# A change to a kernel

A Trainium2 kernel in raw Bass for eight cores. Each change is traced through the code before it is run; then its result is given, and at the end why.

## The inputs

From the reference program:

~~~python
D_MODEL = 1024
BATCH = 8
SEQ = 2048
DEPTH = 2
CHUNK = 64
N_MIXERS = 2
N_LAYERS_A = (DEPTH + 1) // 2
N_LAYERS_B = DEPTH // 2
RMS_EPS = 1e-6
GLA_HEADS = 4
KEY_DIM = D_MODEL // 2
VALUE_DIM = D_MODEL
HEAD_K = KEY_DIM // GLA_HEADS
HEAD_V = VALUE_DIM // GLA_HEADS
GATE_RANK = 16
GATE_NORMALIZER = 16.0
PROJ_A = 2 * KEY_DIM + 2 * VALUE_DIM + GATE_RANK
SPLITS_A = (KEY_DIM, 2 * KEY_DIM, 2 * KEY_DIM + VALUE_DIM, 2 * KEY_DIM + 2 * VALUE_DIM)
CONV_DIM = D_MODEL
CONV_WIDTH = 3
D_FF = 2816
FFN_CONV_WIDTH = 3
kernel_name = 'hybrid_gla_shortconv_convffn_trunk'
def setup_inputs(seed: int = 0) -> dict:
    key = jax.random.key(seed)
    ks = jax.random.split(key, 20)
    nrm = jax.random.normal
    f32 = jnp.float32
    d = D_MODEL
    return {
        'x': nrm(ks[0], (BATCH, SEQ, d), f32),
        'a_norm': 1.0 + 0.05 * nrm(ks[1], (N_LAYERS_A, d), f32),
        'a_w_in': nrm(ks[2], (N_LAYERS_A, d, PROJ_A), f32) * d ** -0.5,
        'a_w_gate_up': nrm(ks[3], (N_LAYERS_A, GATE_RANK, KEY_DIM), f32) * GATE_RANK ** -0.5,
        'a_b_gate': 0.1 * nrm(ks[4], (N_LAYERS_A, KEY_DIM), f32),
        'a_gn': 1.0 + 0.05 * nrm(ks[5], (N_LAYERS_A, VALUE_DIM), f32),
        'a_w_out': nrm(ks[6], (N_LAYERS_A, VALUE_DIM, d), f32) * VALUE_DIM ** -0.5,
        'b_norm': 1.0 + 0.05 * nrm(ks[7], (N_LAYERS_B, d), f32),
        'b_w_in': nrm(ks[8], (N_LAYERS_B, d, 3 * CONV_DIM), f32) * d ** -0.5,
        'b_conv': nrm(ks[9], (N_LAYERS_B, CONV_WIDTH, CONV_DIM), f32) * CONV_WIDTH ** -0.5,
        'b_w_out': nrm(ks[10], (N_LAYERS_B, CONV_DIM, d), f32) * CONV_DIM ** -0.5,
        'f_norm': 1.0 + 0.05 * nrm(ks[11], (DEPTH, d), f32),
        'f_w_up': nrm(ks[12], (DEPTH, d, 2 * D_FF), f32) * d ** -0.5,
        'f_conv': nrm(ks[13], (DEPTH, FFN_CONV_WIDTH, D_FF), f32) * FFN_CONV_WIDTH ** -0.5,
        'f_w_down': nrm(ks[14], (DEPTH, D_FF, d), f32) * D_FF ** -0.5,
        'final_norm': 1.0 + 0.05 * nrm(ks[15], (d,), f32),
    }
~~~

## The kernel

This version passes the check below. Parts that the changes do not touch are left out, as marked.

~~~python
from contextlib import ExitStack
import numpy as np
import concourse.bass as bass
import concourse.mybir as mybir
from concourse.bass_utils import run_bass_kernel_spmd
F32 = mybir.dt.float32
BF16 = mybir.dt.bfloat16
AF = mybir.ActivationFunctionType
ALU = mybir.AluOpType
D = 1024
T = 2048
NCORES = 8
KC = 8
DFF = 2816
NJ = 22
EPS = 1e-6
HEADS = 4
DK = 128
DV = 256
CH = 64
PROJ_A = 3088
NSLOT = 16
VC = {}
_c = 0
for _name, _n in [("a_gn", 8), ("b_conv0", 8), ("b_conv1", 8), ("b_conv2", 8),
                  ("f_conv00", 22), ("f_conv01", 22), ("f_conv02", 22),
                  ("f_conv10", 22), ("f_conv11", 22), ("f_conv12", 22)]:
    VC[_name] = _c
    _c += _n
NV = _c
NCONST = 128 + 128 + 2
GNORM = {"a_norm": 0, "f_norm0": 1, "b_norm": 2, "f_norm1": 3, "final_norm": 4}
NTT = T // 128
class Tok:
    __slots__ = ("sem", "val")
    def __init__(self, sem, val):
        self.sem = sem
        self.val = val
class Buf:
    __slots__ = ("name", "w", "r")
    def __init__(self, name=""):
        self.name = name
        self.w = None
        self.r = {}
class Q:
    def __init__(self, nc, eng, name, is_pe=False):
        self.eng = eng
        self.sem = nc.alloc_semaphore("q_" + name)
        self.n = 0
        self.seen = {}
        self.is_pe = is_pe
        self.name = name
    def wait(self, tok):
        if tok is None:
            return
        if self.seen.get(tok.sem, 0) >= tok.val:
            return
        self.eng.wait_ge(tok.sem, tok.val)
        self.seen[tok.sem] = tok.val
    def deps(self, reads, writes):
        for b in reads:
            self.wait(b.w)
        for b in writes:
            if b.w is not None and not (self.is_pe and b.w.sem is self.sem):
                self.wait(b.w)
            for s, t in b.r.items():
                if s is self.sem:
                    continue
                self.wait(t)
    def done(self, ins, reads, writes):
        self.n += 1
        ins.then_inc(self.sem, 1)
        tok = Tok(self.sem, self.n)
        for b in reads:
            b.r[self.sem] = tok
        for b in writes:
            b.w = tok
            b.r = {}
        return tok
    def op(self, reads, writes, fn):
        self.deps(reads, writes)
        return self.done(fn(), reads, writes)
class DmaQ:
    def __init__(self, nc, eng, name, nsem):
        self.eng = eng
        self.sems = [nc.alloc_semaphore("d_%s%d" % (name, i)) for i in range(nsem)]
        self.cnt = [0] * nsem
        self.i = 0
        self.seen = {}
    def wait(self, tok):
        if tok is None:
            return
        if self.seen.get(tok.sem, 0) >= tok.val:
            return
        self.eng.wait_ge(tok.sem, tok.val)
        self.seen[tok.sem] = tok.val
    def dma(self, out, in_, reads, writes, extra_waits=()):
# ... lines 98 to 101 left out
        for b in writes:
            self.wait(b.w)
            for t in b.r.values():
                self.wait(t)
        k = self.i % len(self.sems)
        self.i += 1
        self.cnt[k] += 16
# ... lines 109 to 118 left out
    def __init__(self, ap, buf, slots):
        self.ap = ap
        self.buf = buf
        self.slots = slots
class Ring:
    def __init__(self, nc, dq, nslot):
        self.nc = nc
        self.dq = dq
        self.nslot = nslot
        self.t = nc.alloc_sbuf_tensor("wring", [128, nslot * 1024], BF16)
        self.bufs = [Buf("ring%d" % i) for i in range(nslot)]
        self.head = 0
    def align(self):
        half = self.nslot // 2
        if self.head % half:
            self.head = (self.head // half + 1) * half
        if self.head >= self.nslot:
            self.head = 0
    def load(self, src, nparts, shape_free):
        nel = int(np.prod(shape_free))
        ns = (nel + 1023) // 1024
        assert ns <= self.nslot
        if self.head + ns > self.nslot:
            self.head = 0
        s0 = self.head
        self.head += ns
        slots = self.bufs[s0:s0 + ns]
        flat = self.t[0:nparts, s0 * 1024: s0 * 1024 + nel]
        if len(shape_free) == 2:
            dst = flat.rearrange("p (a b) -> p a b", b=shape_free[1])
        else:
            dst = flat
        self.dq.dma(dst, src, [], slots)
        return WBlock(dst, slots, slots)
class Prog:
    def __init__(self):
        nc = bass.Bass("TRN2", target_bir_lowering=False)
        self.nc = nc
        dt = nc.dram_tensor
        self.x = dt("x", [T, D], F32, kind="ExternalInput").ap()
        self.vecs_d = dt("vecs", [128, NV], F32, kind="ExternalInput").ap()
        self.consts_d = dt("consts", [128, NCONST], F32, kind="ExternalInput").ap()
        self.gam_d = dt("gam", [5, D], F32, kind="ExternalInput").ap()
        self.a_w_in = dt("a_w_in", [D, PROJ_A], F32, kind="ExternalInput").ap()
        self.a_wgu = dt("a_wgu", [17, 512], F32, kind="ExternalInput").ap()
        self.a_w_out = dt("a_w_out", [D, D], F32, kind="ExternalInput").ap()
        self.b_w_in = dt("b_w_in", [D, 3 * D], F32, kind="ExternalInput").ap()
        self.b_w_out = dt("b_w_out", [D, D], F32, kind="ExternalInput").ap()
        self.f_w_up = dt("f_w_up", [2, D, 2 * DFF], F32, kind="ExternalInput").ap()
        self.f_w_down = dt("f_w_down", [2, DFF, D], F32, kind="ExternalInput").ap()
        self.out = dt("out", [T, D], F32, kind="ExternalOutput").ap()
        self.pe = Q(nc, nc.tensor, "pe", is_pe=True)
        self.act = Q(nc, nc.scalar, "act")
        self.dve = Q(nc, nc.vector, "dve")
        self.gp = Q(nc, nc.gpsimd, "gp")
        self.sp = DmaQ(nc, nc.sync, "sp", 24)
        self.spo = DmaQ(nc, nc.sync, "spo", NTT)
        self.pool = DmaQ(nc, nc.gpsimd, "pool", NSLOT)
        self.ring = Ring(nc, self.pool, NSLOT)
        self.X = nc.alloc_sbuf_tensor("X", [128, NTT, D], F32)
        self.bX = [[Buf("X%d_%d" % (i, n)) for n in range(2)] for i in range(NTT)]
        self.vecs = nc.alloc_sbuf_tensor("vecs_sb", [128, NV], F32)
        self.consts = nc.alloc_sbuf_tensor("consts_sb", [128, NCONST], F32)
        self.identb = nc.alloc_sbuf_tensor("identb", [128, 128], BF16)
        self.onesV = nc.alloc_sbuf_tensor("onesV", [128, 128], BF16)
        self.bconst = Buf("const")
        self.cst = nc.alloc_sbuf_tensor("cst", [128, 2], F32)
        self.GB = [nc.alloc_sbuf_tensor("gamma%d" % i, [128, D], F32) for i in range(2)]
        self.bGB = [Buf("gb0"), Buf("gb1")]
        self.SS = nc.alloc_sbuf_tensor("ss", [128, 2], F32)
        self.RST = nc.alloc_sbuf_tensor("rst", [128, 2], F32)
        self.SQJ = nc.alloc_sbuf_tensor("sqj", [128, D], BF16)
        self.XTM = [nc.alloc_sbuf_tensor("xtm%d" % i, [128, D], BF16) for i in range(2)]
        self.bSS = [Buf("ss0"), Buf("ss1")]
        self.bRST = [Buf("rst0"), Buf("rst1")]
        self.bSQJ = Buf("sqj")
        self.bXTM = [Buf("xtm0"), Buf("xtm1")]
        self.nnorm = 0
        self.PS = nc.alloc_psum_tensor("PS", [128, 8, 512], F32)
        self.bPS = [Buf("ps%d" % i) for i in range(8)]
        self.bank_age = list(range(8))
        self.bank_clock = 8
        self.bank_set = tuple(range(8))
        self.ident = self.consts[:, 0:128]
        self.M1 = self.consts[:, 128:256]
        self.M2 = self.consts[:, 256:258]
        self.build()
    def sbt(self, name, shape, dtype):
        self._uid = self._uid + 1
        return self.nc.sbuf_tensor("%s_u%d" % (name, self._uid), shape, dtype)
    _uid = 0
    def bank(self, n=1):
        best = min(self.bank_set[::n], key=lambda b: max(self.bank_age[b:b + n]))
        for b in range(best, best + n):
            self.bank_age[b] = self.bank_clock
            self.bank_clock += 1
        return best
    def vcol(self, name, j=0):
        c = VC[name] + j
        return self.vecs[:, c:c + 1]
    def barrier(self):
        qs = [self.pe, self.act, self.dve]
        for q in qs:
            for p in qs + [self.gp]:
                if p is not q and p.n > 0:
                    q.wait(Tok(p.sem, p.n))
    def evac_alt(self, idx):
        return self.act if idx % 2 == 0 else self.dve
    def copy_on(self, q, out, in_, reads, writes):
        if q is self.act:
            return q.op(reads, writes, lambda: self.nc.scalar.copy(out, in_))
        return q.op(reads, writes, lambda: self.nc.vector.tensor_copy(out, in_))
    def load_gamma(self, name):
        g = GNORM[name] % 2
        self.sp.dma(self.GB[g][:], self.gam_d[GNORM[name]:GNORM[name] + 1, :].to_broadcast([128, D]),
                    [], [self.bGB[g]])
    def build(self):
        nc = self.nc
        xv = self.x.rearrange("(i p) d -> i p d", p=128)
        self.sp.dma(self.consts[:], self.consts_d, [], [self.bconst])
        self.sp.dma(self.vecs[:], self.vecs_d, [], [self.bconst])
        self.load_gamma("a_norm")
        for i in range(NTT):
            self.sp.dma(self.X[:, i, :], xv[i], [], self.bX[i])
        self.load_gamma("f_norm0")
        self.dve.op([], [self.bconst], lambda: nc.vector.memset(self.onesV[:], 1.0 / DV))
        self.dve.op([], [self.bconst], lambda: nc.vector.memset(self.cst[:, 0:1], EPS))
        self.dve.op([], [self.bconst], lambda: nc.vector.memset(self.cst[:, 1:2], 1.0))
        self.dve.op([self.bconst], [self.bconst], lambda: nc.vector.tensor_copy(self.identb[:], self.ident))
        self.gla()
        with ExitStack() as eso:
            self.XN = eso.enter_context(self.sbt("xn_shared", [128, KC, T], BF16))
            self.bXN = [Buf("xn") for _ in range(NTT)]
            self.out_toks = []
            for i in range(NTT):
                self.norm_tile("f_norm0", i, self.XN, self.bXN, i)
            self.load_gamma("b_norm")
            self.ffn(0, lambda i: self.norm_tile("b_norm", i, self.XN, self.bXN, i))
            self.load_gamma("f_norm1")
            self.sconv(lambda i: self.norm_tile("f_norm1", i, self.XN, self.bXN, i))
            self.load_gamma("final_norm")
            self.ffn(1, self.final_tile)
            for t in self.out_toks:
                self.sp.wait(t)
            for t in self.out_toks[-1:]:
                self.pe.wait(t)
    def rstd_tile(self, i):
        nc = self.nc
        s = self.nnorm % 2
        self.nnorm += 1
        self.act.op(self.bX[i], [self.bSQJ, self.bSS[s]], lambda: nc.scalar.activation(
            self.SQJ[:], self.X[:, i, :], AF.Square, accum_out=self.SS[:, s:s + 1]))
        self.act.op([self.bSS[s], self.bconst], [self.bRST[s]], lambda: nc.scalar.activation(
            self.RST[:, s:s + 1], self.SS[:, s:s + 1], AF.Ln, bias=self.cst[:, 0:1], scale=1.0 / D))
        self.act.op([self.bRST[s]], [self.bRST[s]], lambda: nc.scalar.activation(
            self.RST[:, s:s + 1], self.RST[:, s:s + 1], AF.Exp, scale=-0.5))
        return s
    def norm_tile(self, gname, i, XN, bXN, t):
        nc = self.nc
        g = GNORM[gname] % 2
        s = self.rstd_tile(i)
        self.dve.op(self.bX[i] + [self.bRST[s], self.bGB[g]], [self.bXTM[s]], lambda: nc.vector.scalar_tensor_tensor(
            self.XTM[s][:], self.X[:, i, :], self.RST[:, s:s + 1], self.GB[g][:], ALU.mult, ALU.mult))
        b = self.bank()
        pt = self.PS[:, b, :].bitcast(BF16).rearrange("p (k t) -> p k t", t=128)
        def tr():
            ins = None
            for kc in range(KC):
                ins = nc.tensor.transpose(pt[:, kc, :], self.XTM[s][:, kc * 128:(kc + 1) * 128], self.identb[:])
            return ins
        self.pe.op([self.bXTM[s], self.bconst], [self.bPS[b]], tr)
        self.copy_on(self.act, XN[:, :, t * 128:(t + 1) * 128], pt, [self.bPS[b]], [bXN[t]])
    def final_tile(self, i):
        nc = self.nc
        g = GNORM["final_norm"] % 2
        s = self.rstd_tile(i)
        ov = self.out.rearrange("(i p) d -> i p d", p=128)
        self.dve.op(self.bX[i] + [self.bRST[s], self.bGB[g]], self.bX[i], lambda: nc.vector.scalar_tensor_tensor(
            self.X[:, i, :], self.X[:, i, :], self.RST[:, s:s + 1], self.GB[g][:], ALU.mult, ALU.mult))
        self.out_toks.append(self.spo.dma(ov[i], self.X[:, i, :], self.bX[i], []))
    def rstd_from_psum(self, out, ps, bps, bout):
        nc = self.nc
        self.act.op(bps + [self.bconst], [bout],
                    lambda: nc.scalar.activation(out, ps, AF.Ln, bias=self.cst[:, 0:1]))
        self.act.op([bout], [bout], lambda: nc.scalar.activation(out, out, AF.Exp, scale=-0.5))
    def proj_tile(self, Y, by, w, nk, i, yi):
        nc = self.nc
        rd = list(by)
        for k in range(nk):
            rd += w[k].buf
        for n in range(2):
            b = self.bank()
            def mmd():
                ins = None
                for k in range(nk):
                    ins = nc.tensor.matmul(self.PS[:, b, :], Y[:, k, yi * 128:(yi + 1) * 128],
                                           w[k].ap[:, n * 512:(n + 1) * 512],
                                           start=(k == 0), stop=(k == nk - 1))
                return ins
            self.pe.op(rd, [self.bPS[b]], mmd)
            xs = self.X[:, i, n * 512:(n + 1) * 512]
            self.dve.op([self.bPS[b], self.bX[i][n]], [self.bX[i][n]],
                        lambda: nc.vector.tensor_tensor(xs, xs, self.PS[:, b, :], ALU.add))
    def ffn(self, l, next_tile):
        nc = self.nc
        groups = [(0, 8), (8, 7), (15, 7)]
        GMAX = 8
        with ExitStack() as es:
            XN = self.XN
            bXN = self.bXN
            H = es.enter_context(self.sbt("ffn_h", [128, GMAX, T], BF16))
            bH = [[Buf("h%d_%d" % (j, t)) for t in range(2)] for j in range(GMAX)]
            Gb = [es.enter_context(self.sbt("ffn_g%d" % i, [128, 2 + 1024], F32)) for i in range(2)]
            A = [es.enter_context(self.sbt("ffn_a%d" % i, [128, 1024], F32)) for i in range(2)]
            HAL = es.enter_context(self.sbt("ffn_hal", [128, 4, 2], F32))
            bHAL = [Buf("hal") for _ in range(4)]
            bG = [Buf("g0"), Buf("g1")]
            bA = [Buf("a0"), Buf("a1")]
            wup = self.f_w_up[l].rearrange("(kc p) c -> p kc c", p=128)
            wdn = self.f_w_down[l].rearrange("(j p) c -> j p c", p=128)
            cw = lambda tap, j: self.vcol("f_conv%d%d" % (l, tap), j)
            unit = 0
            for (g0, gn) in groups:
                jj = 0
                while jj < gn:
                    nb = min(4, gn - jj)
                    j0 = g0 + jj
                    self.ring.align()
                    wg = self.ring.load(wup[:, :, j0 * 128:(j0 + nb) * 128], 128, [KC, nb * 128])
                    wu = self.ring.load(wup[:, :, DFF + j0 * 128:DFF + (j0 + nb) * 128], 128, [KC, nb * 128])
                    for hh in range(2):
                        for jb in range(nb):
                            j = j0 + jb
                            s = unit % 2
                            unit += 1
                            pb = self.bank(2)
                            pu = self.bank(2)
                            def mm(w, bank0):
                                ins = None
                                for kc in range(KC):
                                    for t in range(2):
                                        ins = nc.tensor.matmul(
                                            self.PS[:, bank0 + t, :], w.ap[:, kc, jb * 128:(jb + 1) * 128],
                                            XN[:, kc, (hh * 2 + t) * 512:(hh * 2 + t + 1) * 512],
                                            start=(kc == 0), stop=(kc == KC - 1))
                                return ins
                            rxn = bXN[hh * 8:hh * 8 + 8]
                            psg = self.PS[:, pb:pb + 2, :]
                            psu = self.PS[:, pu:pu + 2, :]
                            bg = [self.bPS[pb], self.bPS[pb + 1]]
                            bu = [self.bPS[pu], self.bPS[pu + 1]]
                            self.pe.op(rxn + wg.buf, bg, lambda: mm(wg, pb))
                            self.pe.op(rxn + wu.buf, bu, lambda: mm(wu, pu))
                            self.act.op(bg, [bA[s]], lambda: nc.scalar.activation(
                                A[s][:], psg, AF.Copy, scale=cw(2, j)))
                            self.act.op(bg, [bG[s]], lambda: nc.scalar.copy(Gb[s][:, 2:2 + 1024], psg))
                            if hh == 0:
                                self.dve.op([], [bG[s]], lambda: nc.vector.memset(Gb[s][:, 0:2], 0.0))
                                self.act.op([bG[s]], [bHAL[jb]], lambda: nc.scalar.copy(
                                    HAL[:, jb, :], Gb[s][:, 1024:1026]))
                            else:
                                self.act.op([bHAL[jb]], [bG[s]], lambda: nc.scalar.copy(
                                    Gb[s][:, 0:2], HAL[:, jb, :]))
                            self.dve.op([bG[s], bA[s]], [bA[s]], lambda: nc.vector.scalar_tensor_tensor(
                                A[s][:], Gb[s][:, 1:1025], cw(1, j), A[s][:], ALU.mult, ALU.add))
                            self.dve.op([bG[s], bA[s]], [bA[s]], lambda: nc.vector.scalar_tensor_tensor(
                                A[s][:], Gb[s][:, 0:1024], cw(0, j), A[s][:], ALU.mult, ALU.add))
                            self.act.op([bA[s]], [bA[s]], lambda: nc.scalar.activation(A[s][:], A[s][:], AF.Silu))
                            self.dve.op([bA[s]] + bu, [bH[jj + jb][hh]], lambda: nc.vector.tensor_tensor(
                                H[:, jj + jb, hh * 1024:(hh + 1) * 1024], A[s][:], psu, ALU.mult))
                    jj += nb
                self.ring.align()
                wd = [self.ring.load(wdn[g0 + k], 128, [D]) for k in range(gn)]
                last = g0 == groups[-1][0]
                for i in range(NTT):
                    self.proj_tile(H, [bH[k][i // 8] for k in range(gn)], wd, gn, i, i)
                    if last and i >= 1:
                        next_tile(i - 1)
                if last:
                    next_tile(NTT - 1)
    def sconv(self, next_tile):
        nc = self.nc
        with ExitStack() as es:
            XN = self.XN
            bXN = self.bXN
            Y = es.enter_context(self.sbt("sc_y", [128, KC, T], BF16))
            bY = [[Buf("y%d_%d" % (j, t)) for t in range(4)] for j in range(KC)]
            Cs = [es.enter_context(self.sbt("sc_c%d" % i, [128, 512], F32)) for i in range(2)]
            Zb = [es.enter_context(self.sbt("sc_z%d" % i, [128, 2 + 512], F32)) for i in range(2)]
            A = [es.enter_context(self.sbt("sc_a%d" % i, [128, 512], F32)) for i in range(2)]
            Bs = [es.enter_context(self.sbt("sc_b%d" % i, [128, 512], F32)) for i in range(2)]
            bB = [Buf("b0"), Buf("b1")]
            bC = [Buf("c0"), Buf("c1")]
            bZ = [Buf("z0"), Buf("z1")]
            bA = [Buf("a0"), Buf("a1")]
            win = self.b_w_in.rearrange("(kc p) c -> p kc c", p=128)
            wout = self.b_w_out.rearrange("(j p) c -> j p c", p=128)
            cw = lambda tap, j: self.vcol("b_conv%d" % tap, j)
            NB = 2
            for j0 in range(0, KC, NB):
                self.ring.align()
                ws = [self.ring.load(win[:, :, sg * D + j0 * 128: sg * D + (j0 + NB) * 128], 128, [KC, NB * 128])
                      for sg in range(3)]
                for jb in range(NB):
                    j = j0 + jb
                    for tt in range(4):
                        s = tt % 2
                        pb = [self.bank() for _ in range(3)]
                        def mm(w, bank):
                            ins = None
                            for kc in range(KC):
                                ins = nc.tensor.matmul(self.PS[:, bank, :], w.ap[:, kc, jb * 128:(jb + 1) * 128],
                                                       XN[:, kc, tt * 512:(tt + 1) * 512],
                                                       start=(kc == 0), stop=(kc == KC - 1))
                            return ins
                        for sg in range(3):
                            self.pe.op(bXN[tt * 4:tt * 4 + 4] + ws[sg].buf, [self.bPS[pb[sg]]],
                                       lambda: mm(ws[sg], pb[sg]))
                        self.act.op([self.bPS[pb[1]]], [bC[s]], lambda: nc.scalar.copy(Cs[s][:], self.PS[:, pb[1], :]))
                        self.act.op([self.bPS[pb[0]]], [bB[s]], lambda: nc.scalar.copy(Bs[s][:], self.PS[:, pb[0], :]))
                        if tt == 0:
                            self.dve.op([], [bZ[s]], lambda: nc.vector.memset(Zb[s][:, 0:2], 0.0))
                        else:
                            self.act.op([bZ[1 - s]], [bZ[s]], lambda: nc.scalar.copy(
                                Zb[s][:, 0:2], Zb[1 - s][:, 512:514]))
                        self.dve.op([bC[s], self.bPS[pb[2]]], [bZ[s]], lambda: nc.vector.tensor_tensor(
                            Zb[s][:, 2:514], Cs[s][:], self.PS[:, pb[2], :], ALU.mult))
                        self.act.op([bZ[s]], [bA[s]], lambda: nc.scalar.activation(
                            A[s][:], Zb[s][:, 2:514], AF.Copy, scale=cw(2, j)))
                        self.dve.op([bZ[s], bA[s]], [bA[s]], lambda: nc.vector.scalar_tensor_tensor(
                            A[s][:], Zb[s][:, 1:513], cw(1, j), A[s][:], ALU.mult, ALU.add))
                        self.dve.op([bZ[s], bA[s]], [bA[s]], lambda: nc.vector.scalar_tensor_tensor(
                            A[s][:], Zb[s][:, 0:512], cw(0, j), A[s][:], ALU.mult, ALU.add))
                        self.dve.op([bA[s], bB[s]], [bY[j][tt]], lambda: nc.vector.tensor_tensor(
                            Y[:, j, tt * 512:(tt + 1) * 512], A[s][:], Bs[s][:], ALU.mult))
            self.ring.align()
            wo = [self.ring.load(wout[kc], 128, [D]) for kc in range(KC)]
            for i in range(NTT):
                self.proj_tile(Y, [bY[k][i // 4] for k in range(KC)], wo, KC, i, i)
                if i >= 1:
                    next_tile(i - 1)
            next_tile(NTT - 1)
    def gla(self):
        nc = self.nc
        PS = self.PS
        bPS = self.bPS
        win = self.a_w_in.rearrange("(kc p) c -> p kc c", p=128)
        wout = self.a_w_out.rearrange("(j p) c -> j p c", p=128)
        nextbank = self.bank
        with ExitStack() as es:
            S = [es.enter_context(self.sbt("gl_s%d" % i, [128, HEADS, DV], F32)) for i in range(2)]
            bS = [[Buf("s") for _ in range(HEADS)] for _ in range(2)]
            WGU = es.enter_context(self.sbt("gl_wgu", [32, 512], BF16))
            bWGU = Buf("wgu")
            self.dve.op([], [bWGU], lambda: nc.vector.memset(WGU[:], 0.0))
            self.pool.dma(WGU[0:17, :], self.a_wgu, [], [bWGU])
            self.dve.op([], bS[1], lambda: nc.vector.memset(S[1][:], 0.0))
            for hf in range(2):
                with ExitStack() as esh:
                    QT = esh.enter_context(self.sbt("gl_qt", [128, HEADS, 1024], BF16))
                    bQT = [[Buf("qt") for _ in range(2)] for _ in range(HEADS)]
                    GL = esh.enter_context(self.sbt("gl_gl", [32, 1024], BF16))
                    bGL = Buf("gl")
                    KD = esh.enter_context(self.sbt("gl_kd", [128, 8, 512], BF16))
                    bKD = [Buf("kd") for _ in range(8)]
                    V = esh.enter_context(self.sbt("gl_v", [128, 8, 1024], BF16))
                    bV = [Buf("v") for _ in range(8)]
                    SR = esh.enter_context(self.sbt("gl_sr", [128, KC, 1024], BF16))
                    bSR = [[Buf("sr") for _ in range(2)] for _ in range(KC)]
                    DEC = esh.enter_context(self.sbt("gl_dec", [128, HEADS, 16], F32))
                    bDEC = [Buf("dec") for _ in range(8)]
                    with ExitStack() as esa:
                        XN = esa.enter_context(self.sbt("gl_xn", [128, KC, 1024], BF16))
                        bXN = [Buf("xn") for _ in range(8)]
                        SPt = [esa.enter_context(self.sbt("gl_sp%d" % i, [128, 512], F32)) for i in range(2)]
                        E = [esa.enter_context(self.sbt("gl_e%d" % i, [128, 512], F32)) for i in range(2)]
                        bSP = [Buf("sp0"), Buf("sp1")]
                        bE = [Buf("e0"), Buf("e1")]
                        for i in range(8):
                            self.norm_tile("a_norm", hf * 8 + i, XN, bXN, i)
                        self.dve.op([], [bGL], lambda: nc.vector.memset(GL[:], 0.0))
                        self.dve.op([], [bGL], lambda: nc.vector.memset(GL[0:17, :], 1.0))
                        self.ring.align()
                        wgl = self.ring.load(win[:, :, 3072:3088], 128, [KC, 16])
                        for tt in range(2):
                            b = nextbank()
                            def mmg():
                                ins = None
                                for kc in range(KC):
                                    ins = nc.tensor.matmul(PS[0:16, b, :], wgl.ap[:, kc, :],
                                                           XN[:, kc, tt * 512:(tt + 1) * 512],
                                                           start=(kc == 0), stop=(kc == KC - 1))
                                return ins
                            self.pe.op(bXN[tt * 4:tt * 4 + 4] + wgl.buf, [bPS[b]], mmg)
                            self.act.op([bPS[b]], [bGL], lambda: nc.scalar.copy(
                                GL[0:16, tt * 512:(tt + 1) * 512], PS[0:16, b, :]))
                        wq = self.ring.load(win[:, :, 0:512], 128, [KC, 512])
                        for j in range(HEADS):
                            for tt in range(2):
                                b = nextbank()
                                def mmq():
                                    ins = None
                                    for kc in range(KC):
                                        ins = nc.tensor.matmul(PS[:, b, :], wq.ap[:, kc, j * 128:(j + 1) * 128],
                                                               XN[:, kc, tt * 512:(tt + 1) * 512],
                                                               start=(kc == 0), stop=(kc == KC - 1))
                                    return ins
                                self.pe.op(bXN[tt * 4:tt * 4 + 4] + wq.buf, [bPS[b]], mmq)
                                self.act.op([bPS[b]], [bQT[j][tt]], lambda: nc.scalar.activation(
                                    QT[:, j, tt * 512:(tt + 1) * 512], PS[:, b, :], AF.Copy, scale=float(DK) ** -0.5))
                        self.ring.align()
                        wk = self.ring.load(win[:, :, 512:1024], 128, [KC, 512])
                        def gate_pre(i):
                            s = i % 2
                            b1 = nextbank()
                            self.pe.op([bGL, bWGU], [bPS[b1]], lambda: nc.tensor.matmul(
                                PS[:, b1, :], GL[:, i * 128:(i + 1) * 128], WGU[:, :], start=True, stop=True))
                            self.act.op([bPS[b1]], [bSP[s]], lambda: nc.scalar.activation(
                                SPt[s][:], PS[:, b1, :], AF.Exp, scale=-1.0))
                            self.act.op([bSP[s], self.bconst], [bSP[s]], lambda: nc.scalar.activation(
                                SPt[s][:], SPt[s][:], AF.Ln, bias=self.cst[:, 1:2]))
                        gate_pre(0)
                        for i in range(8):
# ... lines 542 to 545 left out
                            def mmk():
                                ins = None
                                for kc in range(KC):
                                    ins = nc.tensor.matmul(PS[:, b4, :], XN[:, kc, i * 128:(i + 1) * 128], wk.ap[:, kc, :],
                                                           start=(kc == 0), stop=(kc == KC - 1))
                                return ins
                            self.pe.op([bXN[i]] + wk.buf, [bPS[b4]], mmk)
                            b2 = nextbank()
                            self.pe.op([bSP[s], self.bconst], [bPS[b2]], lambda: nc.tensor.matmul(
                                PS[:, b2, :], self.M1, SPt[s][:], start=True, stop=True))
                            b3 = nextbank()
                            def mmt():
                                ins = None
                                for h in range(HEADS):
                                    ins = nc.tensor.matmul(PS[:, b3, h * 2:h * 2 + 2], SPt[s][:, h * 128:(h + 1) * 128],
                                                           self.M2, start=True, stop=True)
                                return ins
                            self.pe.op([bSP[s], self.bconst], [bPS[b3]], mmt)
                            self.act.op([bPS[b2]], [bE[s]], lambda: nc.scalar.activation(E[s][:], PS[:, b2, :], AF.Exp))
                            self.act.op([bPS[b3]], [bDEC[i]], lambda: nc.scalar.activation(
                                DEC[:, :, 2 * i:2 * i + 2],
                                PS[:, b3, 0:8].rearrange("p (h c) -> p h c", c=2), AF.Exp))
# ... lines 568 to 570 left out
                        for vb in range(2):
                            wv = self.ring.load(win[:, :, 1024 + vb * 512:1024 + (vb + 1) * 512], 128, [KC, 512])
                            for i in range(8):
                                b = nextbank()
                                def mmv():
                                    ins = None
                                    for kc in range(KC):
                                        ins = nc.tensor.matmul(PS[:, b, :], XN[:, kc, i * 128:(i + 1) * 128],
                                                               wv.ap[:, kc, :], start=(kc == 0), stop=(kc == KC - 1))
                                    return ins
                                self.pe.op([bXN[i]] + wv.buf, [bPS[b]], mmv)
                                self.copy_on(self.evac_alt(i), V[:, i, vb * 512:(vb + 1) * 512], PS[:, b, :],
                                             [bPS[b]], [bV[i]])
                        self.ring.align()
                        for rb in range(2):
                            wr = self.ring.load(win[:, :, 2048 + rb * 512:2048 + (rb + 1) * 512], 128, [KC, 512])
                            for jb in range(4):
                                j = rb * 4 + jb
                                for tt in range(2):
                                    b = nextbank()
                                    def mmr():
                                        ins = None
                                        for kc in range(KC):
                                            ins = nc.tensor.matmul(PS[:, b, :], wr.ap[:, kc, jb * 128:(jb + 1) * 128],
                                                                   XN[:, kc, tt * 512:(tt + 1) * 512],
                                                                   start=(kc == 0), stop=(kc == KC - 1))
                                        return ins
                                    self.pe.op(bXN[tt * 4:tt * 4 + 4] + wr.buf, [bPS[b]], mmr)
                                    self.act.op([bPS[b]], [bSR[j][tt]], lambda: nc.scalar.activation(
                                        SR[:, j, tt * 512:(tt + 1) * 512], PS[:, b, :], AF.Silu))
                    self.barrier()
                    with ExitStack() as esb:
                        TQ = 4
                        TW = TQ * CH
                        SB = [esb.enter_context(self.sbt("gl_sb%d" % i, [128, HEADS, DV], BF16)) for i in range(2)]
                        bSB = [Buf("sb0"), Buf("sb1")]
                        OT2 = [esb.enter_context(self.sbt("gl_ot%d" % i, [128, KC, TW], F32)) for i in range(2)]
                        OSQ2 = [esb.enter_context(self.sbt("gl_osq", [128, KC, TW], BF16))] * 2
                        RS = esb.enter_context(self.sbt("gl_rs", [128, HEADS, TW], F32))
                        OF2 = [esb.enter_context(self.sbt("gl_of%d" % i, [128, KC, TW], BF16)) for i in range(2)]
                        bTMP = [Buf("tmp0"), Buf("tmp1")]
                        bOF2 = [[Buf("of") for _ in range(KC)] for _ in range(2)]
# ... lines 613 to 619 left out
                            def mmu():
                                ins = None
                                for h in range(HEADS):
                                    ins = nc.tensor.matmul(
                                        PS[:, su + h // 2, (h % 2) * 256:(h % 2 + 1) * 256],
                                        KD[part:part + 64, i, h * 128:(h + 1) * 128],
                                        V[part:part + 64, i, h * 256:(h + 1) * 256], start=True, stop=True)
                                return ins
                            self.pe.op([bKD[i], bV[i]], [bPS[su], bPS[su + 1]], mmu)
                        def emit_state(c):
                            i = c // 2
                            su = (c % 2) * 2
                            sn = (hf * 16 + c) % 2
                            so = 1 - sn
                            for h in range(HEADS):
                                self.dve.op([bS[so][h], bDEC[i], bPS[su + h // 2]], [bS[sn][h]],
                                            lambda: nc.vector.scalar_tensor_tensor(
                                                S[sn][:, h, :], S[so][:, h, :], DEC[:, h, c:c + 1],
                                                PS[:, su + h // 2, (h % 2) * 256:(h % 2 + 1) * 256],
                                                ALU.mult, ALU.add))
                            self.act.op(bS[sn], [bSB[c % 2]], lambda: nc.scalar.copy(SB[c % 2][:], S[sn][:]))
                        def emit_o(c):
                            tq = c // TQ
                            cl = c % TQ
                            bo = 4 + c % 2
                            def mmo():
                                ins = None
                                for j in range(KC):
                                    h, hv = j // 2, j % 2
                                    ins = nc.tensor.matmul(PS[:, bo, j * 64:(j + 1) * 64],
                                                           SB[c % 2][:, h, hv * 128:(hv + 1) * 128],
                                                           QT[:, h, c * 64:(c + 1) * 64], start=True, stop=True)
                                return ins
                            self.pe.op([bSB[c % 2]] + [bQT[h][c // 8] for h in range(HEADS)], [bPS[bo]], mmo)
                            pso = PS[:, bo, :].rearrange("p (j l) -> p j l", l=64)
                            self.act.op([bPS[bo]], [bOT2[tq % 2][cl]], lambda: nc.scalar.copy(
                                OT2[tq % 2][:, :, cl * 64:(cl + 1) * 64], pso))
                            self.act.op([bPS[bo]], [bOSQ2[tq % 2][cl]], lambda: nc.scalar.activation(
                                OSQ2[tq % 2][:, :, cl * 64:(cl + 1) * 64], pso, AF.Square))
                        def emit_post(tq):
                            ot, osq, of = OT2[tq % 2], OSQ2[tq % 2], OF2[tq % 2]
# ... lines 661 to 663 left out
                                def mmn():
                                    nc.tensor.matmul(PS[:, bn, 0:TW], self.onesV[:], osq[:, 2 * h, :], start=True, stop=False)
                                    return nc.tensor.matmul(PS[:, bn, 0:TW], self.onesV[:], osq[:, 2 * h + 1, :],
                                                            start=False, stop=True)
# ... lines 668 to 677 left out
                            for ti in range(2):
                                def grp(ti=ti):
                                    self.proj_tile(of, bof, wo, KC, hf * 8 + tq * 2 + ti, ti)
                                groups.append(grp)
                            return groups
                        self.bank_set = (6, 7)
# ... lines 684 to 689 left out
                        for c in range(16):
# ... lines 691 to 695 left out
                            if pending and c % 2 == 1:
                                pending.pop(0)()
                            if c % TQ == TQ - 1:
                                while pending:
                                    pending.pop(0)()
                                pending = emit_post(c // TQ)
                        while pending:
                            pending.pop(0)()
                        self.bank_set = tuple(range(8))
                    self.barrier()
def _chunkcols(v):
    v = np.asarray(v, dtype=np.float32)
    return np.ascontiguousarray(v.reshape(-1, 128).T)
def make_consts():
    c = np.zeros((128, NCONST), dtype=np.float32)
    c[:, 0:128] = np.eye(128, dtype=np.float32)
    lp = np.arange(128)[:, None]
    l = np.arange(128)[None, :]
    c[:, 128:256] = np.where((lp > l) & (lp // CH == l // CH), -1.0 / 16.0, 0.0)
    c[:, 256:258] = np.where(lp // CH == np.arange(2)[None, :], -1.0 / 16.0, 0.0)
    return c
def make_in_maps(inp, ncores=NCORES):
    vec = np.zeros((128, NV), dtype=np.float32)
    def put(name, v):
        a = _chunkcols(v)
        vec[:, VC[name]:VC[name] + a.shape[1]] = a
# ... lines 722 to 729 left out
    gam = np.ascontiguousarray(np.stack([np.asarray(v, dtype=np.float32) for v in (
        inp["a_norm"][0], inp["f_norm"][0], inp["b_norm"][0], inp["f_norm"][1], inp["final_norm"])]))
    shared = {
        "gam": gam,
# ... lines 734 to 745 left out
    for c in range(ncores):
        m = dict(shared)
        m["x"] = np.ascontiguousarray(x[c])
        maps.append(m)
    return maps
_PROG_CACHE = {}
def get_prog():
    if "p" not in _PROG_CACHE:
        _PROG_CACHE["p"] = Prog()
    return _PROG_CACHE["p"]
def kernel(**inputs):
    prog = get_prog()
    in_maps = make_in_maps(inputs)
    res = run_bass_kernel_spmd(prog.nc, in_maps, core_ids=list(range(NCORES)))
    return np.stack([np.asarray(r["out"], dtype=np.float32) for r in res.results], axis=0)
~~~

## The check

Each version is built for the chip and then run in the instruction-level simulator with its race detector on. The run must end, and the outputs must be finite and agree with the reference within bounds. A version can fail by a data race, a semaphore race, a deadlock, NaN or inf, wrong values, a read of memory that it has not written, or a refusal by the build. The simulator fills memory that was never written with NaN and refuses most reads of bytes that still belong to an earlier tile. The race detector takes semaphore waits and drains, with what follows from them, as order. Queue order serves between TensorE's matmuls and transposes, except in the row-tile case below; on another engine it does not order a compute instruction's write after an earlier compute instruction's read, whatever the distance. It also counts as data races, when nothing orders them, two engines on one PSUM bank and 32-partition quadrant, reads included; two matmuls from different row tiles of one tiling mode into one bank and quadrant; and two Pool instructions in which different Q7 cores both read or both write the same 16 partitions, the cores being counted from each operand's start partition. A wait on an engine's compute instruction covers its earlier compute instructions. Most reads of SBUF or PSUM bytes last written under another tensor's name are refused, padding included.

## Change 1, to the kernel above

~~~diff
--- before.py
+++ after.py
@@ -31,6 +31,7 @@
 NCONST = 128 + 128 + 2
 GNORM = {"a_norm": 0, "f_norm0": 1, "b_norm": 2, "f_norm1": 3, "final_norm": 4}
 NTT = T // 128
+NXTM = 4
 class Tok:
     __slots__ = ("sem", "val")
     def __init__(self, sem, val):
@@ -185,14 +186,15 @@
         self.cst = nc.alloc_sbuf_tensor("cst", [128, 2], F32)
         self.GB = [nc.alloc_sbuf_tensor("gamma%d" % i, [128, D], F32) for i in range(2)]
         self.bGB = [Buf("gb0"), Buf("gb1")]
-        self.SS = nc.alloc_sbuf_tensor("ss", [128, 2], F32)
-        self.RST = nc.alloc_sbuf_tensor("rst", [128, 2], F32)
+        self.SS = nc.alloc_sbuf_tensor("ss", [128, NXTM], F32)
+        self.RST = nc.alloc_sbuf_tensor("rst", [128, NXTM], F32)
         self.SQJ = nc.alloc_sbuf_tensor("sqj", [128, D], BF16)
-        self.XTM = [nc.alloc_sbuf_tensor("xtm%d" % i, [128, D], BF16) for i in range(2)]
-        self.bSS = [Buf("ss0"), Buf("ss1")]
-        self.bRST = [Buf("rst0"), Buf("rst1")]
+        self.XTM = [nc.alloc_sbuf_tensor("xtm%d" % i, [128, D], BF16) for i in range(NXTM)]
+        self.bSS = [Buf("ss") for _ in range(NXTM)]
+        self.bRST = [Buf("rst") for _ in range(NXTM)]
         self.bSQJ = Buf("sqj")
-        self.bXTM = [Buf("xtm0"), Buf("xtm1")]
+        self.bXTM = [Buf("xtm") for _ in range(NXTM)]
+        self.turns = []
         self.nnorm = 0
         self.PS = nc.alloc_psum_tensor("PS", [128, 8, 512], F32)
         self.bPS = [Buf("ps%d" % i) for i in range(8)]
@@ -250,21 +252,25 @@
             self.XN = eso.enter_context(self.sbt("xn_shared", [128, KC, T], BF16))
             self.bXN = [Buf("xn") for _ in range(NTT)]
             self.out_toks = []
-            for i in range(NTT):
+            self.norm_tile("f_norm0", 0, self.XN, self.bXN, 0)
+            self.norm_tile("f_norm0", 1, self.XN, self.bXN, 1)
+            for i in range(2, 9):
                 self.norm_tile("f_norm0", i, self.XN, self.bXN, i)
+                self.turn(2)
+            left = [lambda i=i: self.norm_tile("f_norm0", i, self.XN, self.bXN, i) for i in range(9, NTT)]
             self.load_gamma("b_norm")
-            self.ffn(0, lambda i: self.norm_tile("b_norm", i, self.XN, self.bXN, i))
+            self.ffn(0, left, lambda i: self.norm_tile("b_norm", i, self.XN, self.bXN, i))
             self.load_gamma("f_norm1")
             self.sconv(lambda i: self.norm_tile("f_norm1", i, self.XN, self.bXN, i))
             self.load_gamma("final_norm")
-            self.ffn(1, self.final_tile)
+            self.ffn(1, [], self.final_tile)
             for t in self.out_toks:
                 self.sp.wait(t)
             for t in self.out_toks[-1:]:
                 self.pe.wait(t)
     def rstd_tile(self, i):
         nc = self.nc
-        s = self.nnorm % 2
+        s = self.nnorm % NXTM
         self.nnorm += 1
         self.act.op(self.bX[i], [self.bSQJ, self.bSS[s]], lambda: nc.scalar.activation(
             self.SQJ[:], self.X[:, i, :], AF.Square, accum_out=self.SS[:, s:s + 1]))
@@ -276,9 +282,16 @@
     def norm_tile(self, gname, i, XN, bXN, t):
         nc = self.nc
         g = GNORM[gname] % 2
+        assert len(self.turns) < NXTM
         s = self.rstd_tile(i)
         self.dve.op(self.bX[i] + [self.bRST[s], self.bGB[g]], [self.bXTM[s]], lambda: nc.vector.scalar_tensor_tensor(
             self.XTM[s][:], self.X[:, i, :], self.RST[:, s:s + 1], self.GB[g][:], ALU.mult, ALU.mult))
+        self.turns.append((s, XN, bXN, t))
+    def turn(self, keep=0):
+        while len(self.turns) > keep:
+            self.turn_one(*self.turns.pop(0))
+    def turn_one(self, s, XN, bXN, t):
+        nc = self.nc
         b = self.bank()
         pt = self.PS[:, b, :].bitcast(BF16).rearrange("p (k t) -> p k t", t=128)
         def tr():
@@ -319,7 +332,7 @@
             xs = self.X[:, i, n * 512:(n + 1) * 512]
             self.dve.op([self.bPS[b], self.bX[i][n]], [self.bX[i][n]],
                         lambda: nc.vector.tensor_tensor(xs, xs, self.PS[:, b, :], ALU.add))
-    def ffn(self, l, next_tile):
+    def ffn(self, l, left, next_tile):
         nc = self.nc
         groups = [(0, 8), (8, 7), (15, 7)]
         GMAX = 8
@@ -351,6 +364,11 @@
                             j = j0 + jb
                             s = unit % 2
                             unit += 1
+                            if hh == 1:
+                                while left:
+                                    left.pop(0)()
+                                    self.turn(2)
+                                self.turn()
                             pb = self.bank(2)
                             pu = self.bank(2)
                             def mm(w, bank0):
@@ -386,6 +404,12 @@
                             self.act.op([bA[s]], [bA[s]], lambda: nc.scalar.activation(A[s][:], A[s][:], AF.Silu))
                             self.dve.op([bA[s]] + bu, [bH[jj + jb][hh]], lambda: nc.vector.tensor_tensor(
                                 H[:, jj + jb, hh * 1024:(hh + 1) * 1024], A[s][:], psu, ALU.mult))
+                            for _ in range(2):
+                                if left:
+                                    left.pop(0)()
+                                    self.turn(2)
+                            if not left:
+                                self.turn(1 if jb == 0 else 0)
                     jj += nb
                 self.ring.align()
                 wd = [self.ring.load(wdn[g0 + k], 128, [D]) for k in range(gn)]
@@ -394,6 +418,7 @@
                     self.proj_tile(H, [bH[k][i // 8] for k in range(gn)], wd, gn, i, i)
                     if last and i >= 1:
                         next_tile(i - 1)
+                        self.turn(2)
                 if last:
                     next_tile(NTT - 1)
     def sconv(self, next_tile):
@@ -432,8 +457,12 @@
                                                        start=(kc == 0), stop=(kc == KC - 1))
                             return ins
                         for sg in range(3):
+                            if tt == 3:
+                                self.turn()
                             self.pe.op(bXN[tt * 4:tt * 4 + 4] + ws[sg].buf, [self.bPS[pb[sg]]],
                                        lambda: mm(ws[sg], pb[sg]))
+                        if tt >= 1:
+                            self.turn(max(0, len(self.turns) - 2))
                         self.act.op([self.bPS[pb[1]]], [bC[s]], lambda: nc.scalar.copy(Cs[s][:], self.PS[:, pb[1], :]))
                         self.act.op([self.bPS[pb[0]]], [bB[s]], lambda: nc.scalar.copy(Bs[s][:], self.PS[:, pb[0], :]))
                         if tt == 0:
@@ -457,6 +486,7 @@
                 self.proj_tile(Y, [bY[k][i // 4] for k in range(KC)], wo, KC, i, i)
                 if i >= 1:
                     next_tile(i - 1)
+                    self.turn(2)
             next_tile(NTT - 1)
     def gla(self):
         nc = self.nc
@@ -496,6 +526,8 @@
                         bE = [Buf("e0"), Buf("e1")]
                         for i in range(8):
                             self.norm_tile("a_norm", hf * 8 + i, XN, bXN, i)
+                            self.turn(2)
+                        self.turn()
                         self.dve.op([], [bGL], lambda: nc.vector.memset(GL[:], 0.0))
                         self.dve.op([], [bGL], lambda: nc.vector.memset(GL[0:17, :], 1.0))
                         self.ring.align()
~~~

### Trace

1. The diff hunk by hunk.
- `NXTM = 4` is a new constant.
- `SS` and `RST` grow to [128, 4] F32. `XTM` becomes four tensors of [128, 1024] BF16, and `bSS`, `bRST` and `bXTM` get four entries each. `self.turns` is a new Python list.
- In `build`, tiles 0 and 1 are normed, then 2 to 8 each with `turn(2)`. Tiles 9 to 15 go into `left`, and `ffn` takes `left`.
- `rstd_tile` uses `self.nnorm % NXTM`.
- `norm_tile` stops after the DVE write of `XTM[s]`. `turn_one` does the bank choice, the PE transposes and the ACT copy into XN.
- `ffn` flushes at `hh == 1`, issues up to two left tiles after each unit, and calls `turn(2)` in the down projection.
- `sconv` flushes at `tt == 3`, drains after the matmuls at `tt >= 1`, and calls `turn(2)` in its projection.
- `gla` calls `turn(2)` per tile, then `turn()`.

2. Slot reuse. With s = nnorm % 4, is `XTM[s]` overwritten while its transposes are still unissued? The list holds at most 3 entries before `turn(2)`, and `assert len(self.turns) < NXTM` stops the oldest of four outstanding tiles from being overwritten by a fifth. Once the transposes are issued, `bXTM[s].r` holds the PE token and the DVE write waits on it. `bRST` is tracked the same way; `bSS[s]` is read only by ACT's own Ln, whose token ACT's Exp waits for through `bRST[s].w`. SQJ stays single, and ACT waits on its own `b.w`. This closes.

3. Space. Two more XTM tensors add 4096 bytes per partition, and SS and RST add 16 together. Is that growth small against the room left? The permanent tensors per partition after the change are:
- `wring` 16 × 1024 × 2 = 32768, and X 16 × 1024 × 4 = 65536, giving 98304.
- `vecs_sb`: NV = 8 × 4 + 22 × 6 = 164, so 656 bytes. `consts_sb` is 258 × 4 = 1032. `identb` is 256, `onesV` 256 and `cst` 8. The sum is 100512.
- GB 8192, SS and RST 32, SQJ 2048 and XTM 4 × 2048 = 8192. The sum is 118976.

4. The scoped tensors come on top.
- `ffn`: XN 32768, H 32768, Gb 2 × 4104 = 8208, A 8192, HAL 32, together 81968. The total is 200944.
- `gla`, tensors open through a half: S 8192, WGU 1024, QT 8192, GL 2048, KD 8192, V 16384, SR 16384, DEC 256, together 60672.
- `gla` projection phase adds XN 16384, SPt 4096 and E 4096, together 24576. The total is 204224.
- `gla` recurrence phase has `esa` closed but `esh` and `es` still open. It adds SB 2 × 2048 = 4096, OT2 2 × 8 × 256 × 4 = 16384, one OSQ of 4096, RS 4 × 256 × 4 = 4096 and OF2 8192, together 36864.
- That peak is 118976 + 60672 + 36864 = 216512 bytes.

5. The limit. The Trainium skill's SBUF page gives 224 KiB active per partition less 16 KiB of DMA-descriptor scratch, about 208 KiB usable. In bytes that is 229376 − 16384 = 212992, so the peak exceeds it by 3520 bytes.
Does the same sum agree with the passing code? Before the change it is 216512 − 4112 = 212400, which fits with 592 bytes to spare. The single `gl_osq` used as `* 2` fits such a tight budget. Padding, or any tensor in the lines left out, can only raise the sum. The peak is reached at `OF2`'s `enter_context` in the first half of `gla`, while `Prog()` is still being built. The suspicion stands: the allocator has no room.

6. Suppose space were granted. Which XN tiles are written before the first `ffn(0)` unit? After tiles 0 and 1 the list is [0, 1].
- i = 2 gives [0, 1, 2], and `turn(2)` turns tile 0.
- i = 5 turns tile 3.
- i = 8 turns tile 6 and leaves [7, 8].
The first unit has hh = 0, so the `if hh == 1` flush is skipped. It reads `rxn = bXN[0:8]` and XN columns 0 to 1023. Tile 7 is columns 896 to 1023. `bXN[7].w` is None, so `self.wait(None)` returns at once.
The first turn of tile 7 comes after the unit's last DVE op, when tile 9 is popped from `left` and `turn(2)` runs. In PE program order the matmuls therefore precede even the transposes of tile 7.
`xn_shared` has not been written in those columns. It is opened after the `gla` scopes close, so at its base it would lie over bytes last written as `gl_s` and its neighbours. That is a read of another tensor's data, certain on every schedule.

7. The rest of `left`. After unit 0, tiles 9 and 10 are normed and 7 and 8 turned. After unit 1, 11 and 12. After unit 2, 13 and 14. After unit 3, tile 15 is normed, `left` is empty and `turn(0)` flushes. At hh = 1, tiles 8 to 15 are all present. `load_gamma("b_norm")` writes GB[0] while the left tiles use f_norm0 in GB[1]. This is sound.

8. The handover to `sconv`. `ffn(0)` ends with [13, 14, 15], length 3, and the assert held on entry with 2. Tile 12 is turned, and tt = 0 to 2 read only tiles 0 to 11. At tt = 1, `turn(1)` turns 13 and 14. At tt = 2, keep is 0 and 15 is turned. tt = 3 then reads 12 to 15, all written. The bank choice at those points takes an older bank than the three in `pb`. `sconv` again leaves [13, 14, 15]. In `ffn(1)` unit 0 turns two and unit 1 turns the last, before hh = 1. Closed.

9. Gamma reuse. GB[1] is reloaded for f_norm1 after all f_norm0 DVE reads are issued, and GB[0] for final_norm after all b_norm reads. The DMA waits through `b.r`, as in the printed `for t in b.r.values()`. In `gla`, the added `turn()` empties the list before the first projection and before `esa` closes, so no pending entry names a dead XN.

10. New operands. Transposes stay BF16 to a BF16 view of a whole bank, and the ACT copy reads PSUM and writes SBUF, both legal as before. The split adds no PSUM access outside `bPS` tracking.

11. Weighing. Two faults stand. The later one is the first `ffn(0)` unit reading XN tile 7 before it is written, which needs a built program. The earlier one is the `gla` recurrence peak of 216512 bytes against 212992, met while the tensors are allocated. The forecast is a refusal by the build for lack of SBUF. If the allocator had more room than the skill's figure, the unwritten tile 7 would fail the run instead.

Verdict before the run: the build refuses it (chance of passing: 2 in 100).

### Result

The version was refused by the build.

~~~text
AssertionError: ran out of SBUF while allocating tensor gl_of1_u22 (dt.bfloat16[128, 8, 256]); need 4096B, have 320B (base=229024, top=229344)
  line 786, in get_prog: _PROG_CACHE["p"] = Prog()
  line 207, in __init__: self.build()
  line 250, in build: self.gla()
  line 642, in gla: OF2 = [esb.enter_context(self.sbt("gl_of%d" % i, [128, KC, TW], BF16)) for i in range(2)]
~~~

## Trying a fix

Steps 4 and 5 found this: the two added XTM tensors leave `gl_of1` 320 of its 4096 bytes, 3776 short. Scoping them to the norm phases frees 4096 in the recurrence. Step 6's unturned tile 7 is next; `turn(1)` before `ffn` supplies it.

~~~diff
--- before.py
+++ after.py
@@ -190,5 +190,5 @@
         self.RST = nc.alloc_sbuf_tensor("rst", [128, NXTM], F32)
         self.SQJ = nc.alloc_sbuf_tensor("sqj", [128, D], BF16)
-        self.XTM = [nc.alloc_sbuf_tensor("xtm%d" % i, [128, D], BF16) for i in range(NXTM)]
+        self.XTM = [nc.alloc_sbuf_tensor("xtm%d" % i, [128, D], BF16) for i in range(2)]
         self.bSS = [Buf("ss") for _ in range(NXTM)]
         self.bRST = [Buf("rst") for _ in range(NXTM)]
@@ -252,4 +252,5 @@
             self.XN = eso.enter_context(self.sbt("xn_shared", [128, KC, T], BF16))
             self.bXN = [Buf("xn") for _ in range(NTT)]
+            self.XTM[2:] = [eso.enter_context(self.sbt("xtm_b", [128, D], BF16)) for _ in range(2, NXTM)]
             self.out_toks = []
             self.norm_tile("f_norm0", 0, self.XN, self.bXN, 0)
@@ -258,4 +259,5 @@
                 self.norm_tile("f_norm0", i, self.XN, self.bXN, i)
                 self.turn(2)
+            self.turn(1)
             left = [lambda i=i: self.norm_tile("f_norm0", i, self.XN, self.bXN, i) for i in range(9, NTT)]
             self.load_gamma("b_norm")
@@ -525,4 +527,6 @@
                         bSP = [Buf("sp0"), Buf("sp1")]
                         bE = [Buf("e0"), Buf("e1")]
+                        self.XTM[2:] = [esa.enter_context(self.sbt("xtm_a", [128, D], BF16))
+                                        for _ in range(2, NXTM)]
                         for i in range(8):
                             self.norm_tile("a_norm", hf * 8 + i, XN, bXN, i)
~~~

The recurrence had 320 bytes left before `gl_of1`; moving 4096 out leaves 4416, so 320 remain after it. The projection phase stays at 204224 and the trunk at 200944. `turn()` empties the list before `esa` closes, and the barriers order the reused bytes across engines. The first unit now finds tiles 0 to 7 written, with only tile 8 pending. The remaining risk is a same-engine reuse without a wait, or a left-out line; both look small. Chance of passing: 87 in 100.

The patched version passed the check.

The run confirms that the space suffices and that the patched order holds; the patched version was not run on a chip. It cures both faults for the check. The two scoped `XTM` tensors and `turn(1)` were not tried apart, so the run does not prove the need of `turn(1)`. Given up: tile 7's transposes are issued behind the norm of tile 8 alone, not behind those of tiles 8 and 9. `turn(1)` at `i` = 8 inside the loop would serve as well.

## Why change 1 failed

The rule comes from the message: an SBUF tensor must fit between `base` and `top`, whatever phase needs the permanent tensors below it. Before the change, the two permanent `XTM` tensors left 320 to 336 bytes spare once `OF2` was placed.

The other fault has its own rule: a `Buf` whose `w` is None makes its reader wait for nothing, so a tile's write must be issued before its first reader. Before the change, `norm_tile` made the transposes and the copy itself, and the loop over `NTT` tiles ended before `ffn` began.

On a chip. The build refuses this version, so no program exists and nothing reaches a chip.

The trace in hindsight. The forecast was right, by the right cause. Step 4 decided it: it kept `esh` live and found the recurrence peak, 216512 bytes, which recounts correctly; step 5 named `OF2`.

Step 5 is false twice in its amounts. "exceeds it by 3520 bytes": the message gives 3776. "fits with 592 bytes to spare": the message leaves at most 336 before the change. The sum misses 224 bytes below `base`, and `top` is 32 under 229376.

Step 6's second fault follows from the code, but no run showed it: the first version was never built, and the patched version mends both faults at once.

To carry over. When a change adds buffers to permanent tensors, add up SBUF in bytes for every nested scope and compare the largest phase, not the one the change works in, with the limit; here 4096 bytes met about 320 spare in a phase that the new buffers do not serve.
